# Two transformer layers with latent attention, gated convolution and product-key experts

A Trainium2 kernel in raw Bass, and a series of changes to it. Each change is traced through the code, then its result is given.

The sync engine streams weight tiles into three `W` slots; ScalarE rounds each tile into `WH`, and VectorE or GpSimd subtracts to leave the remainder in `WL`. TensorE forms each line from three matmuls per 128-row chunk, using `WH`, `WL` and the split activations `xh` and `xl`, and alternates between two PSUM banks. The semaphores `landed`, `high_ready`, `low_ready`, `used` and `taken` pass a tile from load to consumed line, while `xl_ready` and `x_split` report that the activations are split. In the expert part one-hot matrices built by VectorE, ScalarE and GpSimd give gate products in PSUM, which VectorE multiplies into `C`. Long tile runs are `Fori` loops whose wait counts rise by a fixed amount on each trip.

## The inputs

The reference program's inputs, by name, type and shape:

~~~text
x: float32 [1, 256, 1024]
c: float32 [1, 1024]
ctx: float32 [1, 256, 1024]
c_ctx: float32 [1024]
mod_w: float32 [2, 1024, 6144]
mod_b: float32 [2, 6144]
norm_mix: float32 [2, 1024]
norm_ffn: float32 [2, 1024]
ab_w_in: float32 [1, 1024, 1184]
q_a_norm: float32 [1, 384]
q_b_w: float32 [1, 384, 768]
kv_a_norm: float32 [1, 256]
kv_b_w: float32 [1, 256, 1024]
q_norm: float32 [1, 96]
k_norm: float32 [1, 96]
pool_w: float32 [1, 4, 128, 128]
pool_scale: float32 [1, 512]
ab_w_out: float32 [1, 1024, 1024]
c_w_in: float32 [1, 1024, 3072]
c_conv: float32 [1, 3, 1024]
c_w_out: float32 [1, 1024, 1024]
peer_wq: float32 [2, 1024, 1024]
peer_keys: float32 [2, 8, 2, 128, 64]
peer_u: float32 [2, 16384, 1024]
peer_v: float32 [2, 16384, 1024]
~~~

## The kernel

This version passes the check below. Parts that the changes do not touch are left out, as marked.

~~~python
from contextlib import ExitStack
import numpy as np
import concourse.bass as bass
from concourse import mybir
F32 = mybir.dt.float32
F32R = mybir.dt.float32r
U32 = mybir.dt.uint32
ALU = mybir.AluOpType
ACT = mybir.ActivationFunctionType
AX = mybir.AxisListType
P = 128
D = 1024
NC = D // P
T = 256
TT = T // P
HEADS = 8
NOPE, ROPE, VH = 64, 32, 64
QH = NOPE + ROPE
Q_LORA, KV_LORA = 384, 256
QC, KVC = Q_LORA // P, KV_LORA // P
GROUPS = 4
WINDOWS = (2, 4, 8, 16)
PAD = 8
KEYS = 128
TOPK = 16
PICKS = HEADS * TOPK
EPS = 1e-6
HROWS = 3 * HEADS
LAYERS = 2
MODS = 6
ROWS = MODS * NC
SLOTS = 3
LATE = 5 * NC + 1
MSLOTS = 4
NEG = -3.0e38
STREAM = [("win", 9), ("wout", NC), ("wq0", HEADS), ("u0", KEYS), ("v0", KEYS),
          ("cin", 3 * NC), ("cout", NC), ("wq1", HEADS), ("u1", KEYS), ("v1", KEYS)]
TILE0, LINE0 = {}, {}
_n = _m = 0
for _name, _count in STREAM:
# ... lines 41 to 43 left out
COUNT = dict(STREAM)
TILES = _n
OUTS = [("ctx", KVC), ("rope", 2), ("qb", HEADS), ("kb", HEADS), ("vb", 4), ("poolw", GROUPS)]
# ... lines 47 to 50 left out
TOPK_AT, PICKS_AT = (0, 36), (24, 60)
SECOND_SCORES, EXPS, TURN = 30, (30, 66), 74
MERGE = 78
AFTER = ((), (0, 1), (2,), (3, 4), (5,), (6, 7))
TAIL = 126
def by_pool(j):
    if j < MERGE:
        return j % 3 == 2 and (j < PICKS_AT[0] or TOPK_AT[1] <= j < PICKS_AT[1])
    return j < TAIL and j % 3 == 0
POOL_LOWS = sum(by_pool(j) for j in range(KEYS))
class Chain:
    def __init__(self, eng, sem):
        self.eng, self.sem, self.n, self.at = eng, sem, 0, None
    def value(self):
        return self.n if self.at is None else self.at + self.n
    def inc(self, ins):
        ins.then_inc(self.sem, 1)
        self.n += 1
    def wait(self):
        self.eng.wait_ge(self.sem, self.value())
    def __call__(self, ins):
        self.inc(ins)
        self.wait()
    def enter(self, i, per):
        self.start, self.per, self.at = self.n, per, i * per
    def leave(self, times):
        assert self.n - self.start == self.per
        self.n, self.at = self.start + times * self.per, None
NORM_BANK = (7, 5, 7, 6, 3, 3, 3)
NORM_CHUNKS = (NC, NC, QC, KVC, NC, NC, NC)
def norms_at(k):
    return [(0, 0, 0), (0, 0, 1), (0, 3, 0), (1, 0, 0), (1, 3, 0)][k]
def hybrid_kernel(nc, xT, ctxT, c_row, c_cols, mod_first, mod_t, mod_b, norms, win_t, wrope, qa_g, kva_g, q_g, k_g, qb_w, kvb_w, pool_w,
# ... lines 84 to 86 left out
    with ExitStack() as ctx:
        def sb(name, shape, dt=F32):
            return ctx.enter_context(nc.sbuf_tensor(name, shape, dt))
        class Sems(dict):
            def __missing__(self, name):
                self[name] = ctx.enter_context(nc.semaphore(name))
                return self[name]
        S = Sems()
        PS = ctx.enter_context(nc.psum_tensor("PS", [P, 8, 512], F32))
        W = [sb(f"W{i}", [P, D]) for i in range(SLOTS)]
        WH = [sb(f"WH{i}", [P, D], F32R) for i in range(SLOTS)]
        WL = [sb(f"WL{i}", [P, D], F32R) for i in range(SLOTS)]
# ... lines 99 to 104 left out
        C = big[:].rearrange("p (k t) -> p k t", t=T)
# ... lines 106 to 108 left out
        M = [o[:, 2 * j:2 * j + 2].rearrange("p a b c -> p (a b c)") for o in (oh1, oh2) for j in range(2)]
        at = [0]
        def scratch(n, shape_str=None, dt=None, **kw):
            a = big[:, at[0]:at[0] + n]
            at[0] += n
            assert at[0] <= KEYS * T, at[0]
            if dt is not None:
                a = a.bitcast(dt)
            return a.rearrange(shape_str, **kw) if shape_str else a
# ... lines 118 to 195 left out
        def _(e):
            def weights(name, j, i=None, per=6):
# ... lines 198 to 202 left out
                else:
                    e.wait_ge(S["low_ready"], per * i + n - SLOTS + 1)
                    s = src[name][bass.ds(per * i + j, 1)]
                e.dma_start(W[n % SLOTS][:], s.rearrange("a p n -> (a p) n")).then_inc(S[f"landed{n % SLOTS}"], 16)
            def rows_tile(m, i=None):
                if i is not None or m >= MSLOTS:
                    e.wait_ge(S["rows_used"], m - MSLOTS + 1 + (0 if i is None else 12 * i))
                s = (mod_first if m < 2 * NC else mod_t)[m:m + 1] if i is None else mod_t[bass.ds(12 * i + m, 1)]
                e.dma_start(M[m % MSLOTS], s.rearrange("a p n -> (a p) n")).then_inc(S[f"rows_landed{m % MSLOTS}"], 16)
# ... lines 212 to 241 left out
            for layer in range(LAYERS):
                wq, u, v = f"wq{layer}", f"u{layer}", f"v{layer}"
                for j in range(SLOTS if layer == 0 else 0, HEADS):
                    weights(wq, j)
                e.wait_ge(S["x_split"], 3 * (layer + 1))
                e.dma_start(keys, keys_t[layer]).then_inc(S["keys_landed"], 16)
                with e.Fori(0, KEYS // 6) as i:
# ... lines 249 to 285 left out
        def _(e):
            nc.gpsimd.memset(ones[:], 1.0).then_inc(S["const"], 1)
            nc.gpsimd.memset(zero[:], 0.0).then_inc(S["const"], 1)
            nc.gpsimd.memset(eps[:], EPS).then_inc(S["const"], 1)
            nc.gpsimd.iota(iota[:], [[1, P]], base=0, channel_multiplier=0,
                           allow_small_or_imprecise_dtypes=True).then_inc(S["const"], 1)
            e.wait_ge(S["const"], 4)
            ch = Chain(e, S["pool_chain"])
            def low(n, up=0):
                e.wait_ge(S["high_ready"], up + n + 1)
                nc.gpsimd.tensor_tensor(WL[n % SLOTS][:], W[n % SLOTS][:], WH[n % SLOTS][:].bitcast(F32), ALU.subtract)\
                    .then_inc(S["pool_low"], 1)
            for layer in range(LAYERS):
                u = TILE0[f"u{layer}"]
                def one_hot(i, b):
                    e.wait_ge(S["g_ready"], 8 * i + layer * (T // 4) + b + 1)
                    ch.inc(nc.gpsimd.tensor_copy(second[:, b // 2 % 2, :], picksT[:, 1, bass.ds(32 * i + 4 * b, 4)]))
                    ch.wait()
                    e.sem_inc(S["pool_turn"], 1)
                    for j in range(4):
                        ins = nc.gpsimd.tensor_scalar(oh2[:, b % 4, j, :], iota[:], second[:, b // 2 % 2, j:j + 1], None,
                                                      ALU.is_equal)
                    ins.then_inc(S["oh_pool"], 1)
                e.wait_ge(S["x_split"], (3, 6)[layer])
                for j in range(MERGE, scratch_at, 12):
                    nc.gpsimd.memset(C[:, j:j + 12, :], 1.0).then_inc(S["filled"], 1)
                for j in range(MERGE):
                    if by_pool(j):
                        low(u + j + SLOTS)
                e.wait_ge(S["picks_turned"], TT * (layer + 1))
                nc.gpsimd.memset(C[:, scratch_at:, :], 1.0).then_inc(S["filled"], 1)
                e.wait_ge(S["picksT"], 6 * (layer + 1))
                with e.Fori(0, 8) as i:
                    ch.enter(i, 4)
                    one_hot(i, 1)
                    low(u + MERGE + SLOTS, 6 * i)
                    one_hot(i, 3)
                    one_hot(i, 5)
                    low(u + MERGE + 3 + SLOTS, 6 * i)
                    one_hot(i, 7)
                    ch.leave(8)
        @block.tensor
        def _(e):
            mm = nc.tensor.matmul
            def linear(name, j, i=None, per=6, fresh=None, chunks=range(NC), heads=False):
                n, line, up = TILE0[name] + j, LINE0[name] + j, 0 if i is None else per * i
                e.wait_ge(S["low_ready"], up + n + 1)
                if line >= 2 or i is not None:
                    e.wait_ge(S["taken"], up + line - 1)
                o = PS[:, line % 2, 0:T]
                h, l = WH[n % SLOTS], WL[n % SLOTS]
                for c in chunks:
                    if fresh is not None:
                        e.wait_ge(S["xl_ready"], fresh * NC + c + 1)
                    if heads and c == HEADS // 2 - 1:
                        e.wait_ge(S["att_o"], HEADS)
                    mm(o, h[:, c * P:(c + 1) * P], xh[:, c, :], start=c == chunks[0], stop=False)
                    mm(o, h[:, c * P:(c + 1) * P], xl[:, c, :], start=False, stop=False)
                    ins = mm(o, l[:, c * P:(c + 1) * P], xh[:, c, :], start=False, stop=c == chunks[-1])
                ins.then_inc(S["used"], 1)
            def out_bank(name, j):
                n = OUT0[name] + j
                if n >= 2:
                    e.wait_ge(S["out_taken"], n - 1)
                return 4 + n % 2
            def norm(k, width=T, first=0, last=None):
                n, at_ = NORM_CHUNKS[k], 1024 if k == 3 else 2048 if k in (1, 5) else 0
                last = n if last is None else last
                for c in range(first, last):
                    e.wait_ge(S["norm_sq"], sum(NORM_CHUNKS[:k]) + c + 1)
                    ins = mm(PS[:, NORM_BANK[k], 0:width], ones[:], sq[:, at_ + c * width:at_ + (c + 1) * width],
                             start=c == 0, stop=c == n - 1)
                if last == n:
                    ins.then_inc(S["norm_ss"], 1)
# ... lines 360 to 370 left out
            e.wait_ge(S["base"], 3 * 16)
            for g in range(4):
                e.wait_ge(S["mod_row"], g + 1)
                for c in range(4 * g, 4 * g + 4):
                    ins = mm(PS[:, 6, 2 * c:2 * c + 2], m2[0:2, c * P:(c + 1) * P], ident[0:2, 0:2], start=True, stop=True)
            ins.then_inc(S["mod_turned"], 1)
            for j in range(COUNT["win"]):
                if j == QC:
                    e.wait_ge(S["norm_out"], 2)
                if QC <= j < QC + KVC:
                    e.wait_ge(S[f"landed{j % SLOTS}"], 16 * (j // SLOTS + 1))
                    b = out_bank("ctx", j - QC)
                    for c in range(NC):
                        ins = mm(PS[:, b, 0:T], W[j % SLOTS][:, c * P:(c + 1) * P], xmc[:, c, :], start=c == 0, stop=c == NC - 1)
                    ins.then_inc(S["out_ready"], 1)
                linear("win", j, fresh=0 if j == 0 else None)
                if j == 0:
                    norm(1)
                elif j == 3:
                    norm(2)
                elif j == 4:
                    e.wait_ge(S["mixw"], 13 * 16)
# ... lines 393 to 408 left out
            for h in range(HEADS):
# ... lines 410 to 415 left out
                if h == 1:
                    e.wait_ge(S["out_taken"], OUT0["kb"])
                    e.wait_ge(S["taken"], COUNT["win"])
                    e.wait_ge(S["norm_rt"], 4)
                    for j in range(4):
# ... lines 421 to 459 left out
            def scores(k):
                h, t = divmod(k, TT)
                e.wait_ge(S["head_n"], 3 if k < 2 else 6)
                if k >= 4:
                    e.wait_ge(S["att_exp"], k - 3)
                mm(PS[:, k % 4, :], q_all[0:QH, h, t * P:(t + 1) * P], k_all[0:QH, h, :], start=True,
                   stop=True).then_inc(S["att_s"], 1)
            def turn(k):
                e.wait_ge(S["att_p"], k + 1)
                if k >= 2:
                    e.wait_ge(S["att_c"], k - 1)
                for j in range(4):
                    ins = mm(PS[:, 4 + k % 2, j * P:(j + 1) * P], pe2[:, k % 2, j * P:(j + 1) * P], diag[:, k % 2, :],
                             start=True, stop=True)
                ins.then_inc(S["att_t"], 1)
            def values(h):
                e.wait_ge(S["att_c"], 2 * h + 2)
                if h >= 2:
                    e.wait_ge(S["att_o"], h - 1)
                lo = h % 2 * VH
                for j in range(4):
                    ins = mm(PS[lo:lo + VH, 6 + h % 2, 0:T], v_all[:, j, h * VH:(h + 1) * VH], pT[:, h % 2, j, :],
                             start=j == 0, stop=j == 3)
                ins.then_inc(S["att_v"], 1)
# ... lines 484 to 486 left out
                if k + 3 < HEADS * TT:
                    scores(k + 3)
                turn(k)
                if k % 2 == 0 and k:
                    values(k // 2 - 1)
            values(HEADS - 1)
            e.wait_ge(S["pool_split"], 1)
            e.wait_ge(S["att_o"], HEADS - 2)
            for n in range(NC):
                linear("wout", n, chunks=(4, 5, 6, 7, 0, 1, 2, 3), heads=n == 0)
                if n:
                    norm(4, first=n - 1, last=n)
            for layer in range(LAYERS):
                if layer == 1:
                    e.wait_ge(S["y_out0"], 2)
                    norm(5)
                    with e.Fori(0, NC // 2) as i:
                        for j in range(6):
                            linear("cin", j, i, fresh=2 if j == 0 else None)
                    e.wait_ge(S["x_split"], 5)
                    for n in range(NC):
                        linear("cout", n)
                        if n:
                            norm(6, first=n - 1, last=n)
                norm(4 if layer == 0 else 6, first=NC - 1)
                for h in range(HEADS):
                    linear(f"wq{layer}", h, fresh=2 * layer + 1 if h == 0 else None)
                u, v = f"u{layer}", f"v{layer}"
                def key_scores(t):
                    if t:
                        e.wait_ge(S["topk_read"], HEADS * (TT * layer + t))
                    for half in range(2):
                        lo = half * 64
                        for h in range(HEADS):
                            ins = mm(PS[:, 2 + 2 * half + h // 4, h % 4 * P:(h % 4 + 1) * P],
                                     q[lo:lo + 64, h, t * P:(t + 1) * P], keys[lo:lo + 64, h, :], start=True, stop=True)
                    ins.then_inc(S["scores_ready"], 1)
                def blocks(first, last):
                    with e.Fori(0, (last - first) // 6) as i:
                        for j in range(6):
                            linear(u, first + j, i)
# ... lines 528 to 589 left out
        def _(e):
            act = nc.scalar.activation
            ch = Chain(e, S["act_chain"])
            def high(n, up=0):
                if n >= SLOTS:
                    e.wait_ge(S["used"], up + n - SLOTS + 1)
                e.wait_ge(S[f"landed{n % SLOTS}"], 16 * (n // SLOTS + 1) + (0 if isinstance(up, int) else up_slots[0]))
                act(WH[n % SLOTS][:], W[n % SLOTS][:], ACT.Copy).then_inc(S["high_ready"], 1)
            up_slots = [0]
            def line(name, j, up=0):
                e.wait_ge(S["used"], up + TILE0[name] + j + 1)
                return PS[:, (LINE0[name] + j) % 2, 0:T]
            def ready(name, j):
                n = OUT0[name] + j
                e.wait_ge(S["out_ready"], n + 1)
                return PS[:, 4 + n % 2, :]
            def squares(a, n, at_=0, chunks=NC):
                act(sq[:, at_:at_ + n], a, ACT.Square).then_inc(S["norm_sq"], chunks)
            def root(k, n, width=T):
                e.wait_ge(S["norm_ss"], k + 1)
                if k in (2, 4, 5, 6):
                    e.wait_ge(S["norm_out"], 1 if k == 2 else k)
                r = rs[:, 0:T] if k == 1 else rs[:, 2 * T:4 * T] if k == 3 else rinv[:]
                act(r, PS[:, NORM_BANK[k], 0:width], ACT.Sqrt, bias=eps[:], scale=width / (n * P)).then_inc(S["norm_rt"], 1)
            def shifted(k, which):
                layer, r, _ = norms_at(which)
                for c in range(NC):
                    e.wait_ge(S["norm_t"], k * NC + c + 1)
                    a = layer * ROWS + r * NC + c
                    act(xh[:, c, :], xm[:, c, :], ACT.Identity, bias=mod[:, a:a + 1]).then_inc(S["norm_h"], 1)
            e.wait_ge(S["cols_landed"], 16)
            act(scol[:], scol[:], ACT.Silu).then_inc(S["silu"], 1)
# ... lines 622 to 627 left out
            for g in range(4):
# ... lines 629 to 631 left out
                e.wait_ge(S["rows_used"], 4 * g + 4)
                act(m2[0:2, g * 512:(g + 1) * 512], PS[0:2, 2 + g, :], ACT.Copy).then_inc(S["mod_row"], 1)
            shifted(0, 0)
            e.wait_ge(S["ctx_landed"], 16)
            squares(ctx_x, NC * T, 2048)
            root(1, NC * T)
            for j in range(COUNT["win"]):
                if QC <= j < QC + KVC:
                    c = j - QC
                    r = ready("ctx", c)[:, 0:T]
                    act(sq[:, 1024 + 2 * c * T:1024 + (2 * c + 1) * T], r, ACT.Square)
                    act(ckv[:, c, 0:T], r, ACT.Copy).then_inc(S["out_taken"], 1)
                high(j + SLOTS)
                r = line("win", j)
# ... lines 646 to 651 left out
                else:
                    e.wait_ge(S["pad_zero"], 1)
                    dst = hp[:, j - QC - KVC, PAD:PAD + T]
                act(dst, r, ACT.Copy).then_inc(S["taken"], 1)
                if j == 5:
                    root(2, QC * T)
                    e.wait_ge(S["mixw"], 13 * 16)
                    for side in range(2):
                        r = ready("rope", side)[NOPE:QH, 0:T]
                        act(sq[NOPE:QH, side * T:(side + 1) * T], r, ACT.Square)
                        act(kro[NOPE:QH, side * T:(side + 1) * T], r, ACT.Copy, scale=kg[NOPE:QH, :]).then_inc(S["out_taken"], 1)
                elif j == 6:
                    root(3, KVC * 2 * T, width=2 * T)
            for h in range(HEADS):
                r = ready("qb", h)[0:QH, 0:T]
                act(qsq[0:QH, h * T:(h + 1) * T], r, ACT.Square).then_inc(S["head_sq"], 1)
                act(q_all[0:QH, h, :], r, ACT.Copy, scale=qg[0:QH, 0:1]).then_inc(S["out_taken"], 1)
            for h in range(HEADS):
                r = ready("kb", h)[0:NOPE, :]
                act(sq[0:NOPE, h * 2 * T:(h + 1) * 2 * T], r, ACT.Square).then_inc(S["head_sq"], 1)
                act(k_all[0:NOPE, h, :], r, ACT.Copy, scale=kg[0:NOPE, :]).then_inc(S["out_taken"], 1)
            for kc in range(4):
                act(v_all[:, kc, :], ready("vb", kc), ACT.Copy).then_inc(S["out_taken"], 1)
            e.wait_ge(S["head_ss"], 1)
            act(hr[0:HROWS, :], PS[0:HROWS, 2, 0:T], ACT.Sqrt, bias=eps[0:HROWS, :], scale=1.0 / QH).then_inc(S["head_rt"], 1)
            for g in range(GROUPS):
                act(mix[:, 4 + g, :], ready("poolw", g)[:, 0:T], ACT.Copy, scale=pls[:, g:g + 1])\
                    .then_inc(S["out_taken"], 1)
            def exps(k):
                e.wait_ge(S["att_m"], k + 1)
                if k >= 2:
                    e.wait_ge(S["att_t"], k - 1)
                act(pe2[:, k % 2, :], PS[:, k % 4, :], ACT.Exp, bias=small[:, k:k + 1],
                    accum_out=small[:, 16 + k:17 + k]).then_inc(S["att_exp"], 1)
            exps(0)
            for k in range(HEADS * TT):
# ... lines 688 to 693 left out
                act(pT[:, h % 2, :, t * P:(t + 1) * P],
                    PS[:, 4 + k % 2, :].rearrange("p (j t) -> p j t", j=4), ACT.Copy).then_inc(S["att_c"], 1)
            def sums_squares(name, n):
                e.wait_ge(S["taken"], LINE0[name] + n + 1)
                squares(x[:, n, :], T, n * T, 1)
            act(warm[:], eps[:], ACT.Sqrt)
            for n in range(NC):
                high(TILE0["wout"] + n + SLOTS)
                sums_squares("wout", n)
            for layer in range(LAYERS):
                u, v = f"u{layer}", f"v{layer}"
                if layer == 1:
                    act(warm[:], eps[:], ACT.Sqrt)
                    for c in range(NC):
                        e.wait_ge(S["x_new"], NC + c + 1)
                        squares(x[:, c, :], T, 2048 + c * T, 1)
                    root(5, NC * T)
                    shifted(2, 3)
                    with e.Fori(0, NC // 2) as i:
                        up_slots[0] = 32 * i
                        for j in range(6):
                            high(TILE0["cin"] + j + SLOTS, 6 * i)
                            n, k = divmod(j, 3)
                            if k == 0:
                                e.wait_ge(S["conv_taken"], 2 * i + n + 1)
                            act(conv_h[:, n, k, :], line("cin", j, 6 * i), ACT.Copy).then_inc(S["taken"], 1)
                    e.wait_ge(S["used"], TILE0["cout"])
                    for c in range(0, NC, 2):
                        e.wait_ge(S["conv_taken"], c + 4)
                        act(xh[:, c:c + 2, :], mix[:, c:c + 2, :], ACT.Copy).then_inc(S["mix_h"], 1)
                    act(warm[:], eps[:], ACT.Sqrt)
                    for n in range(NC):
                        high(TILE0["cout"] + n + SLOTS)
                        sums_squares("cout", n)
                root(4 if layer == 0 else 6, NC * T)
                shifted(1 if layer == 0 else 3, 2 if layer == 0 else 4)
                for h in range(HEADS):
                    high(TILE0[f"wq{layer}"] + h + SLOTS)
                    act(q[:, h, :], line(f"wq{layer}", h), ACT.Copy).then_inc(S["taken"], 1)
                def blocks(first, last):
                    act(warm[:], eps[:], ACT.Gelu)
                    with e.Fori(0, (last - first) // 6) as i:
                        up_slots[0] = 32 * i
                        for j in range(6):
                            high(TILE0[u] + first + j + SLOTS, 6 * i)
                            act(C[:, bass.ds(6 * i + first + j, 1), :], line(u, first + j, 6 * i), ACT.Gelu)\
                                .then_inc(S["taken"], 1)
                def gate_exp(t):
                    e.wait_ge(S["gate_d"], TT * layer + t + 1)
                    act(picks[:, t, 2, :], top, ACT.Exp).then_inc(S["gate_e"], 1)
# ... lines 744 to 747 left out
                blocks(EXPS[1], MERGE)
                def merged(j, up=0):
                    high(TILE0[u] + j + SLOTS, up)
                    e.wait_ge(S["ge_used"], up + layer * (KEYS - MERGE) + j - MERGE + 1)
                    act(ge[:, j % 2, :], line(u, j, up), ACT.Gelu).then_inc(S["taken"], 1)
                def one_hot(i, b):
                    e.wait_ge(S["g_ready"], 8 * i + layer * (T // 4) + b + 1)
                    for j in range(4):
                        ins = act(oh1[:, b % 4, j, :], iota[:], ACT.Abs, scale=-1.0,
                                  bias=picksT[:, 0, bass.ds(32 * i + 4 * b + j, 1)])
                    ch(ins)
                    for j in range(4):
                        ins = act(oh1[:, b % 4, j, :], oh1[:, b % 4, j, :], ACT.Relu, scale=-1.0,
                                  bias=picksT[:, 2, bass.ds(32 * i + 4 * b + j, 1)])
                    ins.then_inc(S["oh_act"], 1)
                e.wait_ge(S["picksT"], 6 * (layer + 1))
                with e.Fori(0, 8) as i:
                    ch.enter(i, 4)
                    up_slots[0] = 32 * i
                    one_hot(i, 1)
                    merged(MERGE, 6 * i)
                    one_hot(i, 3)
                    merged(MERGE + 1, 6 * i)
                    one_hot(i, 5)
                    merged(MERGE + 2, 6 * i)
                    merged(MERGE + 3, 6 * i)
                    one_hot(i, 7)
                    merged(MERGE + 4, 6 * i)
                    merged(MERGE + 5, 6 * i)
                    ch.leave(8)
                for j in range(TAIL, KEYS):
                    merged(j)
                def c_high(j, up=0):
                    if j >= 2:
                        e.wait_ge(S["used"], up + TILE0[v] + j - 1)
                    src_ = C[:, j, :] if isinstance(up, int) else C[:, bass.ds(up + j, 1), :]
                    act(ch_[:, j % 2, :], src_, ACT.Copy).then_inc(S["c_high"], 1)
                e.wait_ge(S["g_taken"], 4 + (layer + 1) * (T // 4))
                e.wait_ge(S["ge_used"], (layer + 1) * (KEYS - MERGE) + 2)
                c_high(0)
                c_high(1)
                with e.Fori(0, 20) as i:
                    up_slots[0] = 32 * i
                    for j in range(6):
                        c_high(j + 2, 6 * i)
                        high(TILE0[v] + j + SLOTS, 6 * i)
                for j in range(120, KEYS):
                    if j + 2 < KEYS:
                        c_high(j + 2)
                    if j < KEYS - 1 and TILE0[v] + j + SLOTS < TILES:
                        high(TILE0[v] + j + SLOTS)
                e.wait_ge(S["used"], TILE0[v] + KEYS)
                e.wait_ge(S["c_low"], (layer + 1) * KEYS)
                for k in range(2):
                    act(y[:, 0, k * 512:(k + 1) * 512], PS[:, 2 + k, :], ACT.Copy).then_inc(S["y_out0"], 1)
                if layer < LAYERS - 1:
                    high(TILE0[v] + KEYS - 1 + SLOTS)
        @block.vector
        def _(e):
            v_ = nc.vector
            ch = Chain(e, S["dve_chain"])
            tt, stt, ts = v_.tensor_tensor, v_.scalar_tensor_tensor, v_.tensor_scalar
            def low(n, up=0):
                e.wait_ge(S["high_ready"], up + n + 1)
                tt(WL[n % SLOTS][:], W[n % SLOTS][:], WH[n % SLOTS][:].bitcast(F32), ALU.subtract).then_inc(S["low_ready"], 1)
            def row(m, dst=None, i=None):
                e.wait_ge(S[f"rows_landed{m % MSLOTS}"], 16 * (m // MSLOTS + 1) + (0 if i is None else i))
                w = M[m % MSLOTS]
                v_.tensor_tensor_reduce(out=w, in0=w, in1=cb[:], scale=1.0, scalar=0.0, op0=ALU.mult, op1=ALU.add,
                                        accum_out=mod[:, m:m + 1] if dst is None else dst).then_inc(S["rows_used"], 1)
            def add_bias(first, last):
                e.wait_ge(S["rows_used"], last)
                ch(tt(mod[:, first:last], mod[:, first:last], modb[:, first:last], ALU.add))
            def line(name, j):
                e.wait_ge(S["used"], TILE0[name] + j + 1)
                return PS[:, (LINE0[name] + j) % 2, 0:T]
            def mrow(layer, k, col=0):
                a = layer * ROWS + k * NC
                return modx[:, k * NC:(k + 1) * NC] if col else mod[:, a:a + NC]
            def gains(k):
                layer, r, col = norms_at(k)
                ch(stt(aff[:, k, :], mrow(layer, r + 1, col), 1.0, nrm[:, 0 if r == 0 else 1, layer, :], ALU.add, ALU.mult))
            def norm(k, src_, dst, which=None, gain=None, chunks=NC, width=T):
                e.wait_ge(S["norm_rt"], k + 1)
                r = rs[:, 0:T] if k == 1 else rs[:, 2 * T:4 * T] if k == 3 else rinv[:]
                ch(v_.reciprocal(r, r))
                for c in range(chunks):
                    g = gain[:, c:c + 1] if which is None else aff[:, which, c:c + 1]
                    ch.inc(stt(dst[:, c, :], src_[:, c, :], g, r, ALU.mult, ALU.mult))
                ch.wait()
                if which is not None:
                    layer, r_, col = norms_at(which)
                    for c in range(chunks):
                        ch.inc(ts(dst[:, c, :], dst[:, c, :], mrow(layer, r_, col)[:, c:c + 1], None, ALU.add))
                    ch.wait()
                e.nop().then_inc(S["norm_out"], 1)
            def norm_split(k, n, which, keep=False):
                layer, r_, _ = norms_at(which)
                shift = mrow(layer, r_)
                e.wait_ge(S["norm_rt"], k + 1)
                ch(v_.reciprocal(rinv[:], rinv[:]))
                for c in range(NC + 2):
                    if c < NC:
                        stt(xm[:, c, :], x[:, c, :], aff[:, which, c:c + 1], rinv[:], ALU.mult, ALU.mult)\
                            .then_inc(S["norm_t"], 1)
                    if c >= 2:
                        b = c - 2
                        e.wait_ge(S["norm_h"], n * NC + b + 1)
                        stt(xl[:, b, :], xm[:, b, :], shift[:, b:b + 1], xh[:, b, :].bitcast(F32), ALU.add, ALU.subtract)\
                            .then_inc(S["xl_ready"], 1)
                e.wait_ge(S["xl_ready"], (n + 1) * NC)
                e.nop().then_inc(S["x_split"], 1)
                if keep:
                    for c in range(NC):
                        ch.inc(ts(xm[:, c, :], xm[:, c, :], shift[:, c:c + 1], None, ALU.add))
                    ch.wait()
                e.nop().then_inc(S["norm_out"], 1)
            def split(a, first, last, done):
                ch(v_.tensor_copy(xh[:, first:last, :], a[:, first:last, :]))
                ins = tt(xl[:, first:last, :], a[:, first:last, :], xh[:, first:last, :].bitcast(F32), ALU.subtract)
                ins.then_inc(done, 1)
            def residual(a, layer, r, n):
                return stt(x[:, n, :], a, mrow(layer, r)[:, n:n + 1], x[:, n, :], ALU.mult, ALU.add)
            v_.memset(small[:, 63:64], 0.0).then_inc(S["g_ready"], 4)
            v_.memset(small[:, 62:63], 0.0).then_inc(S["g_taken"], 4)
            v_.memset(small[:, 61:62], 0.0).then_inc(S["conv_taken"], 2)
            v_.memset(small[:, 60:61], 0.0).then_inc(S["ge_used"], 2)
            v_.memset(hp, 0.0)
# ... lines 876 to 906 left out
            ch(tt(kr, kr, cos, ALU.mult))
            tt(kr, kr, rs[NOPE:QH, 0:T], ALU.add).then_inc(S["roped"], 1)
            e.wait_ge(S["roped"], 1)
            ch(v_.tensor_copy(k_all[NOPE:QH], kro[NOPE:QH, :].unsqueeze(1).broadcast_to([ROPE, HEADS, 2 * T])))
            e.wait_ge(S["taken"], COUNT["win"])
            for g, w in enumerate(WINDOWS):
                cur, n, size = hp[:, g, :], T + 2 * PAD, 1
# ... lines 914 to 922 left out
                ch(tt(pooled[:, g, :], pooled[:, g, :], hp[:, g, PAD:PAD + T], ALU.subtract))
            e.nop().then_inc(S["pooled"], GROUPS)
            e.wait_ge(S["rot"], 2)
            for n, b in enumerate((6, 0)):
                a = q_all[NOPE:QH, 4 * n:4 * n + 4, :]
                t2 = rs[NOPE:QH, 0:4 * T].rearrange("p (h t) -> p h t", t=T)
                ch(tt(t2, PS[NOPE:QH, b:b + 2, :].rearrange("p b (h t) -> p (b h) t", t=T),
                      sin.unsqueeze(1).broadcast_to([ROPE, 4, T]), ALU.mult))
                ch(tt(a, a, cos.unsqueeze(1).broadcast_to([ROPE, 4, T]), ALU.mult))
                ch(tt(a, a, t2, ALU.add))
            e.nop().then_inc(S["roped"], 1)
            e.wait_ge(S["head_rt"], 1)
            ch(v_.reciprocal(hr[0:HROWS, :], hr[0:HROWS, :]))
            ts(hr[0:HEADS, :], hr[0:HEADS, :], float(QH) ** -0.5, None, ALU.mult).then_inc(S["head_rs"], 1)
            e.wait_ge(S["out_taken"], OUT0["poolw"] + GROUPS)
            split(mix, 4, 8, S["pool_split"])
            for n in range(6):
                e.wait_ge(S["head_b"], n + 1)
                a = q_all[0:QH, 4 * n:4 * n + 4, :] if n < 2 else k_all[0:QH, 2 * (n - 2):2 * (n - 1), :]
                a = a.rearrange("p h t -> p (h t)")
                b = (4, 6, 2)[n % 3]
                tt(a, a, PS[0:QH, b:b + 2, :].rearrange("p b t -> p (b t)"), ALU.mult).then_inc(S["head_n"], 1)
            def maxes(k):
                e.wait_ge(S["att_s"], k + 1)
                v_.tensor_reduce(small[:, k:k + 1], PS[:, k % 4, :], AX.X, ALU.max, negate=True).then_inc(S["att_m"], 1)
            def head_out(h):
                e.wait_ge(S["att_v"], h + 1)
                lo = h % 2 * VH
                a, hi = PS[lo:lo + VH, 6 + h % 2, 0:T], xh[lo:lo + VH, h // 2, :]
                ch(v_.tensor_copy(hi, a))
                tt(xl[lo:lo + VH, h // 2, :], a, hi.bitcast(F32), ALU.subtract).then_inc(S["att_o"], 1)
                e.wait_ge(S["att_o"], h + 1)
            maxes(0)
            maxes(1)
            for k in range(HEADS * TT):
                if k + 2 < HEADS * TT:
                    maxes(k + 2)
                e.wait_ge(S["att_exp"], k + 1)
                ch(v_.reciprocal(small[:, 32 + k % 8:33 + k % 8], small[:, 16 + k:17 + k]))
                ts(diag[:, k % 2, :], ident[:], small[:, 32 + k % 8:33 + k % 8], None, ALU.mult).then_inc(S["att_p"], 1)
                if k % 2 == 1 and k >= 3:
                    head_out(k // 2 - 1)
                row(3 * NC + 1 + k)
            head_out(HEADS - 1)
            e.nop().then_inc(S["x_split"], 1)
            for n in range(NC):
                residual(line("wout", n), 0, 2, n).then_inc(S["taken"], 1)
                low(TILE0["wout"] + n + SLOTS)
            e.wait_ge(S["taken"], LINE0["wout"] + NC)
            e.nop().then_inc(S["x_new"], NC)
            add_bias(3 * NC, 5 * NC)
            gains(2)
            for layer in range(LAYERS):
                u, v = f"u{layer}", f"v{layer}"
                if layer == 1:
                    norm_split(5, 2, 3)
                    ch(v_.memset(conv_u, 0.0))
                    with e.Fori(0, NC // 2) as i:
                        ch.enter(i, 8)
                        for n in range(2):
                            for k in range(3):
                                low(TILE0["cin"] + 3 * n + k + SLOTS, 6 * i)
                            e.wait_ge(S["taken"], 6 * i + LINE0["cin"] + 3 * n + 3)
                            h_ = conv_h[:, n]
                            u_ = conv_u[:, n]
                            ch(tt(u_[:, 1:T + 1], h_[:, 1, :], h_[:, 2, :], ALU.mult))
                            ch(ts(conv_s, u_[:, 0:T], cvw[:, 0, bass.ds(2 * i + n, 1)], None, ALU.mult))
                            ch(stt(conv_s, u_[:, 1:T + 1], cvw[:, 1, bass.ds(2 * i + n, 1)], conv_s, ALU.mult, ALU.add))
                            ch(stt(conv_s, u_[:, 2:T + 2], cvw[:, 2, bass.ds(2 * i + n, 1)], conv_s, ALU.mult, ALU.add))
                            tt(mix[:, bass.ds(2 * i + n, 1), :], h_[:, 0, :], conv_s, ALU.mult).then_inc(S["conv_taken"], 1)
                            e.wait_ge(S["conv_taken"], 2 * i + n + 3)
                        ch.leave(NC // 2)
                    for c in range(0, NC, 2):
                        e.wait_ge(S["mix_h"], c // 2 + 1)
                        ins = tt(xl[:, c:c + 2, :], mix[:, c:c + 2, :], xh[:, c:c + 2, :].bitcast(F32), ALU.subtract)
                    ins.then_inc(S["x_split"], 1)
                    for n in range(NC):
                        residual(line("cout", n), 1, 2, n).then_inc(S["taken"], 1)
                        low(TILE0["cout"] + n + SLOTS)
                    e.wait_ge(S["taken"], LINE0["cout"] + NC)
                    e.nop().then_inc(S["x_new"], NC)
                if layer == 0:
                    norm_split(4, 1, 2)
# ... lines 1006 to 1019 left out
                def pair_topk(h):
                    e.nop().then_inc(S["topk_read"], 1)
                    ch(tt(cand.rearrange("p (a b) -> p a b", a=TOPK), sel_v[:, 0, :].unsqueeze(2).broadcast_to([P, TOPK, TOPK]),
                          sel_v[:, 1, :].unsqueeze(1).broadcast_to([P, TOPK, TOPK]), ALU.add))
# ... lines 1024 to 1053 left out
                def low_of_pool(j, i=0):
                    e.wait_ge(S["low_ready"], 6 * i + TILE0[u] + j + SLOTS)
                    done = layer * POOL_LOWS + sum(by_pool(k) for k in range(j + 1))
                    e.wait_ge(S["pool_low"], 2 * i + done)
                    e.nop().then_inc(S["low_ready"], 1)
                for j in range(MERGE):
                    if not by_pool(j):
# ... lines 1061 to 1080 left out
                e.wait_ge(S["filled"], fills * (layer + 1))
                e.wait_ge(S["taken"], LINE0[u] + MERGE)
                def one_hot(i, b):
                    e.wait_ge(S["g_ready"], 8 * i + layer * (T // 4) + b + 1)
                    tt(oh2[:, b % 4], iota[:].unsqueeze(1).broadcast_to([P, 4, P]),
                       picksT[:, 1, bass.ds(32 * i + 4 * b, 4)].unsqueeze(2).broadcast_to([P, 4, P]), ALU.is_equal)
                    for j in range(4):
                        ins = ts(oh1[:, b % 4, j, :], iota[:], picksT[:, 0, bass.ds(32 * i + 4 * b + j, 1)],
                                 picksT[:, 2, bass.ds(32 * i + 4 * b + j, 1)], ALU.is_equal, ALU.mult)
                    ins.then_inc(S["oh_dve"], 1)
                def times_block(j, i=None):
                    up = 0 if i is None else 6 * i
                    e.wait_ge(S["taken"], up + LINE0[u] + j + 1)
                    groups = T // 4 if i is None else 8 * i + sum(map(len, AFTER[:j - MERGE]))
                    e.wait_ge(S["g_taken"], groups + layer * (T // 4) + 4)
                    c = C[:, j, :] if i is None else C[:, bass.ds(up + j, 1), :]
                    tt(c, ge[:, j % 2, :], c, ALU.mult).then_inc(S["ge_used"], 1)
                def times_gates(i, b, j):
                    e.wait_ge(S["ge_used"], 6 * i + layer * (KEYS - MERGE) + j + 3)
                    e.wait_ge(S["g_ready"], 8 * i + layer * (T // 4) + b + 5)
                    c = C[:, :, bass.ds(32 * i + 4 * b, 4)]
                    tt(c, PS[:, 2 + b % 4, :].rearrange("p (t k) -> p k t", t=4), c, ALU.mult).then_inc(S["g_taken"], 1)
                with e.Fori(0, 8) as i:
                    one_hot(i, 0)
                    for j in range(6):
                        if not by_pool(MERGE + j):
                            low(TILE0[u] + MERGE + j + SLOTS, 6 * i)
                        times_block(MERGE + j, i)
                        if j in (0, 2, 3):
                            one_hot(i, (2, None, 4, 6)[j])
                        for b in AFTER[j]:
                            times_gates(i, b, j)
                        if by_pool(MERGE + j):
                            low_of_pool(MERGE + j, i)
                for j in range(TAIL, KEYS):
                    low(TILE0[u] + j + SLOTS)
                    times_block(j)
                def c_low(j, up=0):
                    e.wait_ge(S["c_high"], up + layer * KEYS + j + 1)
                    src_ = C[:, j, :] if isinstance(up, int) else C[:, bass.ds(up + j, 1), :]
                    tt(cl_[:, j % 2, :], src_, ch_[:, j % 2, :].bitcast(F32), ALU.subtract).then_inc(S["c_low"], 1)
                c_low(0)
                c_low(1)
# ... lines 1124 to 1164 left out
def tiles(w):
    n = w.shape[1] // P
    return w.reshape(NC, P, n, P).transpose(2, 1, 0, 3).reshape(n, P, D)
def rows(a, chunks):
    return a.reshape(chunks, P).T
def constants():
# ... lines 1171 to 1186 left out
def kernel(**inputs):
# ... lines 1188 to 1226 left out
    args = {k: nc.dram_tensor(k, v.shape, F32, kind="ExternalInput").ap() for k, v in arrays.items()}
    args["out"] = nc.dram_tensor("out", (P, NC, T), F32, kind="ExternalOutput").ap()
# ... lines 1229 to 1232 left out
~~~

## The check

Each version is built for the chip and then run in the instruction-level simulator with its race detector on. The run must end, and the outputs must be finite and agree with the reference within bounds. A version can fail by a data race (a PSUM bank conflict among them), a semaphore race, a deadlock, NaN or inf, wrong values, a read of memory that it has not written, or a refusal by the build. The simulator fills memory that was never written with NaN and refuses most reads of bytes that still belong to an earlier tile.

## Change 1, to the kernel above

This one passes the check and is taken as given; some later changes start from it.

~~~diff
--- before.py
+++ after.py
@@ -31,6 +31,7 @@
 ROWS = MODS * NC
 SLOTS = 3
 LATE = 5 * NC + 1
+EARLY = 8
 MSLOTS = 4
 NEG = -3.0e38
 STREAM = [("win", 9), ("wout", NC), ("wq0", HEADS), ("u0", KEYS), ("v0", KEYS),
@@ -327,7 +328,7 @@
         @block.tensor
         def _(e):
             mm = nc.tensor.matmul
-            def linear(name, j, i=None, per=6, fresh=None, chunks=range(NC), heads=False):
+            def linear(name, j, i=None, per=6, fresh=None, chunks=range(NC), heads=False, conv=False):
                 n, line, up = TILE0[name] + j, LINE0[name] + j, 0 if i is None else per * i
                 e.wait_ge(S["low_ready"], up + n + 1)
                 if line >= 2 or i is not None:
@@ -712,15 +713,18 @@
                     with e.Fori(0, NC // 2) as i:
                         up_slots[0] = 32 * i
                         for j in range(6):
-                            high(TILE0["cin"] + j + SLOTS, 6 * i)
                             n, k = divmod(j, 3)
+                            if k < 2:
+                                high(TILE0["cin"] + j + SLOTS, 6 * i)
                             if k == 0:
                                 e.wait_ge(S["conv_taken"], 2 * i + n + 1)
                             act(conv_h[:, n, k, :], line("cin", j, 6 * i), ACT.Copy).then_inc(S["taken"], 1)
+                            if k == 2:
+                                high(TILE0["cin"] + j + SLOTS, 6 * i)
                     e.wait_ge(S["used"], TILE0["cout"])
-                    for c in range(0, NC, 2):
-                        e.wait_ge(S["conv_taken"], c + 4)
-                        act(xh[:, c:c + 2, :], mix[:, c:c + 2, :], ACT.Copy).then_inc(S["mix_h"], 1)
+                    for c in range(NC):
+                        e.wait_ge(S["conv_taken"], c + 3)
+                        act(xh[:, c, :], mix[:, c, :], ACT.Copy).then_inc(S["mix_h"], 1)
                     act(warm[:], eps[:], ACT.Sqrt)
                     for n in range(NC):
                         high(TILE0["cout"] + n + SLOTS)
@@ -931,6 +935,8 @@
                 ch(tt(a, a, cos.unsqueeze(1).broadcast_to([ROPE, 4, T]), ALU.mult))
                 ch(tt(a, a, t2, ALU.add))
             e.nop().then_inc(S["roped"], 1)
+            for m in range(3 * NC + 1, 3 * NC + 1 + EARLY):
+                row(m)
             e.wait_ge(S["head_rt"], 1)
             ch(v_.reciprocal(hr[0:HROWS, :], hr[0:HROWS, :]))
             ts(hr[0:HEADS, :], hr[0:HEADS, :], float(QH) ** -0.5, None, ALU.mult).then_inc(S["head_rs"], 1)
@@ -962,7 +968,8 @@
                 ts(diag[:, k % 2, :], ident[:], small[:, 32 + k % 8:33 + k % 8], None, ALU.mult).then_inc(S["att_p"], 1)
                 if k % 2 == 1 and k >= 3:
                     head_out(k // 2 - 1)
-                row(3 * NC + 1 + k)
+                if k % 2 == 0 and 3 * NC + 1 + EARLY + k // 2 < LATE:
+                    row(3 * NC + 1 + EARLY + k // 2)
             head_out(HEADS - 1)
             e.nop().then_inc(S["x_split"], 1)
             for n in range(NC):
@@ -980,7 +987,7 @@
                     with e.Fori(0, NC // 2) as i:
                         ch.enter(i, 8)
                         for n in range(2):
-                            for k in range(3):
+                            for k in range(2):
                                 low(TILE0["cin"] + 3 * n + k + SLOTS, 6 * i)
                             e.wait_ge(S["taken"], 6 * i + LINE0["cin"] + 3 * n + 3)
                             h_ = conv_h[:, n]
@@ -991,11 +998,13 @@
                             ch(stt(conv_s, u_[:, 2:T + 2], cvw[:, 2, bass.ds(2 * i + n, 1)], conv_s, ALU.mult, ALU.add))
                             tt(mix[:, bass.ds(2 * i + n, 1), :], h_[:, 0, :], conv_s, ALU.mult).then_inc(S["conv_taken"], 1)
                             e.wait_ge(S["conv_taken"], 2 * i + n + 3)
+                            low(TILE0["cin"] + 3 * n + 2 + SLOTS, 6 * i)
                         ch.leave(NC // 2)
-                    for c in range(0, NC, 2):
-                        e.wait_ge(S["mix_h"], c // 2 + 1)
-                        ins = tt(xl[:, c:c + 2, :], mix[:, c:c + 2, :], xh[:, c:c + 2, :].bitcast(F32), ALU.subtract)
-                    ins.then_inc(S["x_split"], 1)
+                    for c in range(NC):
+                        e.wait_ge(S["mix_h"], c + 1)
+                        tt(xl[:, c, :], mix[:, c, :], xh[:, c, :].bitcast(F32), ALU.subtract).then_inc(S["mix_split"], 1)
+                    e.wait_ge(S["mix_split"], NC)
+                    e.nop().then_inc(S["x_split"], 1)
                     for n in range(NC):
                         residual(line("cout", n), 1, 2, n).then_inc(S["taken"], 1)
                         low(TILE0["cout"] + n + SLOTS)
@@ -1103,11 +1112,11 @@
                 with e.Fori(0, 8) as i:
                     one_hot(i, 0)
                     for j in range(6):
+                        if j in (0, 2, 3):
+                            one_hot(i, (2, None, 4, 6)[j])
                         if not by_pool(MERGE + j):
                             low(TILE0[u] + MERGE + j + SLOTS, 6 * i)
                         times_block(MERGE + j, i)
-                        if j in (0, 2, 3):
-                            one_hot(i, (2, None, 4, 6)[j])
                         for b in AFTER[j]:
                             times_gates(i, b, j)
                         if by_pool(MERGE + j):
~~~

## Change 2, on top of change 1

~~~diff
--- before.py
+++ after.py
@@ -338,6 +338,8 @@
                 for c in chunks:
                     if fresh is not None:
                         e.wait_ge(S["xl_ready"], fresh * NC + c + 1)
+                    if conv:
+                        e.wait_ge(S["mix_split"], c + 1)
                     if heads and c == HEADS // 2 - 1:
                         e.wait_ge(S["att_o"], HEADS)
                     mm(o, h[:, c * P:(c + 1) * P], xh[:, c, :], start=c == chunks[0], stop=False)
@@ -375,6 +377,7 @@
                 for c in range(4 * g, 4 * g + 4):
                     ins = mm(PS[:, 6, 2 * c:2 * c + 2], m2[0:2, c * P:(c + 1) * P], ident[0:2, 0:2], start=True, stop=True)
             ins.then_inc(S["mod_turned"], 1)
+            e.wait_ge(S["x_split"], 1)
             for j in range(COUNT["win"]):
                 if j == QC:
                     e.wait_ge(S["norm_out"], 2)
@@ -384,7 +387,7 @@
                     for c in range(NC):
                         ins = mm(PS[:, b, 0:T], W[j % SLOTS][:, c * P:(c + 1) * P], xmc[:, c, :], start=c == 0, stop=c == NC - 1)
                     ins.then_inc(S["out_ready"], 1)
-                linear("win", j, fresh=0 if j == 0 else None)
+                linear("win", j)
                 if j == 0:
                     norm(1)
                 elif j == 3:
@@ -491,27 +494,28 @@
                 if k % 2 == 0 and k:
                     values(k // 2 - 1)
             values(HEADS - 1)
-            e.wait_ge(S["pool_split"], 1)
-            e.wait_ge(S["att_o"], HEADS - 2)
+            e.wait_ge(S["x_split"], 2)
             for n in range(NC):
-                linear("wout", n, chunks=(4, 5, 6, 7, 0, 1, 2, 3), heads=n == 0)
+                linear("wout", n)
                 if n:
                     norm(4, first=n - 1, last=n)
             for layer in range(LAYERS):
                 if layer == 1:
                     e.wait_ge(S["y_out0"], 2)
                     norm(5)
+                    e.wait_ge(S["x_split"], 4)
                     with e.Fori(0, NC // 2) as i:
                         for j in range(6):
-                            linear("cin", j, i, fresh=2 if j == 0 else None)
+                            linear("cin", j, i)
                     e.wait_ge(S["x_split"], 5)
                     for n in range(NC):
                         linear("cout", n)
                         if n:
                             norm(6, first=n - 1, last=n)
                 norm(4 if layer == 0 else 6, first=NC - 1)
+                e.wait_ge(S["x_split"], 3 * (layer + 1))
                 for h in range(HEADS):
-                    linear(f"wq{layer}", h, fresh=2 * layer + 1 if h == 0 else None)
+                    linear(f"wq{layer}", h)
                 u, v = f"u{layer}", f"v{layer}"
                 def key_scores(t):
                     if t:
~~~

The change replaces the tensor engine's per-chunk waits on `xl_ready`, and its `pool_split` and `att_o` waits before `wout`, with waits on `x_split`. Two things are to be checked: whether `x_split` reaching 2 implies that `split(mix, 4, 8, ...)` and every `head_out` have finished writing `xh` and `xl`, and whether each awaited `x_split` count is reached without tensor work queued behind that wait.

`split(mix, 4, 8, S["pool_split"])` writes `xh` chunks 4 to 7 under `ch`, which waits, then `xl` with one subtract. Behind it in VectorE's queue come six `head_n` products, sixteen `maxes` and eight `head_out` calls. Each `head_out` ends with `e.wait_ge(S["att_o"], h + 1)`, so `att_o` is 8 before the nop that raises `x_split` to 2. The Trainium skill, "VectorE: DVE Perf Modes", states that, for a read on the same engine, one intervening vector operation removes a stale view of the previous write; dozens follow the split, and those that raise `att_o` complete behind it in a strict FIFO queue. Count 2 covers all eight chunks.

Counts 1, 3, 4 and 6 follow `e.wait_ge(S["xl_ready"], (n + 1) * NC)` in `norm_split`, the same count the replaced `fresh` wait asked for at `c = 7`. `linear` signals `used` only after its last chunk, so the matmuls formerly issued between sent no signal. `norm(5)` stands before the wait for 4, and `norm(4 if layer == 0 else 6, first=NC - 1)` before those for 3 and 6. Count 2 needs `att_v` at 8, given by `values(HEADS - 1)` above its wait. No count needs later tensor work.

Verdict: it passes the check.

Result: the version passed the check.

## Change 3, on top of change 1

~~~diff
--- before.py
+++ after.py
@@ -338,6 +338,8 @@
                 for c in chunks:
                     if fresh is not None:
                         e.wait_ge(S["xl_ready"], fresh * NC + c + 1)
+                    if conv:
+                        e.wait_ge(S["mix_split"], c + 1)
                     if heads and c == HEADS // 2 - 1:
                         e.wait_ge(S["att_o"], HEADS)
                     mm(o, h[:, c * P:(c + 1) * P], xh[:, c, :], start=c == chunks[0], stop=False)
@@ -504,9 +506,8 @@
                     with e.Fori(0, NC // 2) as i:
                         for j in range(6):
                             linear("cin", j, i, fresh=2 if j == 0 else None)
-                    e.wait_ge(S["x_split"], 5)
                     for n in range(NC):
-                        linear("cout", n)
+                        linear("cout", n, conv=n == 0)
                         if n:
                             norm(6, first=n - 1, last=n)
                 norm(4 if layer == 0 else 6, first=NC - 1)
~~~

The change drops the tensor engine's wait for `x_split` at 5 before `cout` and makes the first `cout` line wait on `mix_split` chunk by chunk. Two things are to be checked: whether `mix_split` at `c + 1` implies that chunk `c` of both `xh` and `xl` is written, and whether those chunks are overwritten only after the last `cin` matmuls have read them.

ScalarE waits for `conv_taken` at `c + 3`, which is the memset's 2 plus `c + 1` finished products, then copies `mix[:, c, :]` into `xh[:, c, :]` and raises `mix_h`. VectorE waits for `mix_h` at `c + 1`, subtracts into `xl[:, c, :]`, and that subtract raises `mix_split` on completion. The eight subtracts pass through one strict FIFO queue in chunk order, so a count of `c + 1` stands for chunks 0 to `c` in both buffers. Line `n == 0` walks `c` from 0 to 7 and so waits up to 8. Lines 1 to 7 come later in the tensor engine's program and need no further wait.

Before its first copy ScalarE waits for `used` at `TILE0["cout"]`: 9 + 8 + 8 + 128 + 128 + 24 = 305 tiles, the last 24 being `cin`. `linear` attaches `used` to the last matmul of a line, and matmuls complete in program order. Every `cin` read of `xh` and `xl` is over by then. The `xl` writes come behind `mix_h`, hence behind the same wait.

Verdict: it passes the check.

Result: the version passed the check.

## Change 4, on top of change 3

~~~diff
--- before.py
+++ after.py
@@ -720,13 +720,10 @@
                             if k == 0:
                                 e.wait_ge(S["conv_taken"], 2 * i + n + 1)
                             act(conv_h[:, n, k, :], line("cin", j, 6 * i), ACT.Copy).then_inc(S["taken"], 1)
-                            if k == 2:
-                                high(TILE0["cin"] + j + SLOTS, 6 * i)
                     e.wait_ge(S["used"], TILE0["cout"])
-                    for c in range(NC):
-                        e.wait_ge(S["conv_taken"], c + 3)
-                        act(xh[:, c, :], mix[:, c, :], ACT.Copy).then_inc(S["mix_h"], 1)
-                    act(warm[:], eps[:], ACT.Sqrt)
+                    for c in range(0, NC, 2):
+                        e.wait_ge(S["conv_taken"], c + 4)
+                        act(xh[:, c:c + 2, :], mix[:, c:c + 2, :], ACT.Copy).then_inc(S["mix_h"], 1)
                     for n in range(NC):
                         high(TILE0["cout"] + n + SLOTS)
                         sums_squares("cout", n)
@@ -736,7 +733,6 @@
                     high(TILE0[f"wq{layer}"] + h + SLOTS)
                     act(q[:, h, :], line(f"wq{layer}", h), ACT.Copy).then_inc(S["taken"], 1)
                 def blocks(first, last):
-                    act(warm[:], eps[:], ACT.Gelu)
                     with e.Fori(0, (last - first) // 6) as i:
                         up_slots[0] = 32 * i
                         for j in range(6):
@@ -773,8 +769,8 @@
                     merged(MERGE, 6 * i)
                     one_hot(i, 3)
                     merged(MERGE + 1, 6 * i)
+                    merged(MERGE + 2, 6 * i)
                     one_hot(i, 5)
-                    merged(MERGE + 2, 6 * i)
                     merged(MERGE + 3, 6 * i)
                     one_hot(i, 7)
                     merged(MERGE + 4, 6 * i)
@@ -799,7 +795,7 @@
                 for j in range(120, KEYS):
                     if j + 2 < KEYS:
                         c_high(j + 2)
-                    if j < KEYS - 1 and TILE0[v] + j + SLOTS < TILES:
+                    if TILE0[v] + j + SLOTS < TILES:
                         high(TILE0[v] + j + SLOTS)
                 e.wait_ge(S["used"], TILE0[v] + KEYS)
                 e.wait_ge(S["c_low"], (layer + 1) * KEYS)
~~~

The change removes the `high` call for `k == 2` in the `cin` loop, copies `mix` into `xh` two chunks at a time, drops two `warm` activations, moves one `merged` call and widens the tail `high` condition. Two things are to be checked: whether `high` still runs exactly once for every tile that `low` awaits through `high_ready`, and whether `mix_h` reaches every count the vector engine awaits.

`STREAM` puts `v0` at tile 9 + 8 + 8 + 128 = 153. At `j = 127` the tail's `TILE0[v] + j + SLOTS` is 283, below `TILES`, so the widened condition calls `high(283)`. The line under `if layer < LAYERS - 1` stays and calls it again. Both write `WH[283 % SLOTS]`, which is `WH[1]`. Between them ScalarE waits for `used` at 281, which speaks of tiles through 280, and for `c_low` at 128, which reaches back to `c_high(127)`, issued at `j = 125`. Neither wait covers the first copy, so the second write to `WH[1]` is unordered against it. On a chip `high_ready` would also run one ahead, and `low` of tile 284 would pass before its rounding.

In layer 1, `mix_h` receives four increments while VectorE waits for 1 to 8, so it would stop at 5. Dropping the `k == 2` call also leaves eight tiles without `high`: offsets 5, 8 and so on to 23 in `cin`, and offset 26, which is a `cout` tile. ScalarE reaches both only after the tail of layer 0, so the data race on `WH[1]` is met first.

Verdict: it fails with a data race.

Result: the version failed with a data race.

~~~text
RaceCondition: Single-core race (core 0)
WRITE(WH1) without proper synchronization with prior op WRITE(WH1) which is Activation instruction #939, but this WRITE is only synchronized with Activation instructions through #936.
Prior Instruction I-6602 : ACT Activation wait:S[landed1]>=1520 out=[dt.float32r@WH1_set:[[1024, 128], [1, 1024]]] in=[dt.float32@W1_set:[[1024, 128], [1, 1024]], 0, 1, 0] func=ActivationFunctionType.Copy  update:S[high_ready]++1
Current Instruction I-6609 : ACT Activation wait:S[landed1]>=1520 out=[dt.float32r@WH1_set:[[1024, 128], [1, 1024]]] in=[dt.float32@W1_set:[[1024, 128], [1, 1024]], 0, 1, 0] func=ActivationFunctionType.Copy  update:S[high_ready]++1
~~~
